# A change to a kernel

A Trainium2 kernel in Tile. Each change is traced through the code before it is run; then its result is given, and at the end why.

## The inputs

From the reference program:

~~~python
D_MODEL = 2048
BATCH = 1
SEQ = 512
DEPTH = 1
D_MIX = D_MODEL
POOL_WIDTH = D_MIX // 2
SSM_WIDTH = D_MIX - POOL_WIDTH
POOL_WINDOWS = (2, 4, 8, 16)
N_POOL_GROUPS = len(POOL_WINDOWS)
POOL_GROUP = POOL_WIDTH // N_POOL_GROUPS
SSM_GROUP = 16
N_SSM_GROUPS = SSM_WIDTH // SSM_GROUP
SSM_STATE = 64
PLE_DIM = 256
EPS = 1e-6
DT_MIN = 1e-3
DT_MAX = 1e-1
A_RE_MAX = -1e-4
HEAD_DIM = 128
N_HEADS_TOTAL = D_MODEL // HEAD_DIM
N_HEADS_A = N_HEADS_TOTAL // 2
N_HEADS_B = N_HEADS_TOTAL - N_HEADS_A
DIFF_QK_DIM = HEAD_DIM // 2
WIDTH_A = N_HEADS_A * HEAD_DIM
WIDTH_B = N_HEADS_B * HEAD_DIM
MIX_WIDTH = WIDTH_A + WIDTH_B
IN_PROJ_WIDTH = 3 * WIDTH_A + 3 * WIDTH_B
DILATED_PATTERNS = ((128, 1), (512, 4), (2048, 16))
D_FF = -(-8 * D_MODEL // (3 * 256)) * 256
ROPE_THETA = 10000.0
RMS_EPS = 1e-6
Q_BLOCK = 128
_drawn_inputs = setup_inputs
def setup_inputs(seed=0):
    out = dict(first_inputs(seed))
    for name, value in second_inputs(seed + 1).items():
        if name != "x":
            out[name + "_2"] = value
    return out
def setup_inputs(seed=0):
    import zlib
    import numpy as np
    out = dict(_drawn_inputs(seed))
    spreads = {}
    factors = {'norm_gain': 5.49,
     'pool_scale': 8.0,
     'a_re': 64.0,
     'a_im': 41.984,
     'log_dt': 42.064,
     'b_re': 59.024,
     'b_im': 59.128,
     'c_re': 59.432,
     'c_im': 58.4,
     'final_gain': 2.741,
     'g_pre_attn_2': 3.83,
     'g_out_a_2': 22.126,
     'lambda_k1_2': 4.821,
     'lambda_q2_2': 64.0,
     'lambda_k2_2': 64.0,
     'g_subln_b_2': 24.564,
     'g_post_attn_2': 10.019,
     'g_pre_ffn_2': 2.985,
     'g_post_ffn_2': 11.849,
     'w_ple_gate': 2.99}
    for name, (base, spread) in spreads.items():
        noise = np.random.default_rng([zlib.crc32(name.encode()), seed]).standard_normal(out[name].shape)
        drawn = base * np.exp(spread * noise) if base else spread * noise
        out[name] = __import__('jax').numpy.asarray(drawn.astype(out[name].dtype))
    for name, factor in factors.items():
        out[name] = (out[name] * factor).astype(out[name].dtype)
    return out
~~~

## The kernel

This version passes the check below. Parts that the changes do not touch are left out, as marked.

~~~python
import math
from contextlib import ExitStack
import numpy as np
import concourse.bass as bass
import concourse.tile as tile
from concourse import mybir
from concourse.masks import make_identity
F32 = mybir.dt.float32
F32R = mybir.dt.float32r
I32 = mybir.dt.int32
AF = mybir.ActivationFunctionType
ALU = mybir.AluOpType
MUL, ADD, SUB, MAX = ALU.mult, ALU.add, ALU.subtract, ALU.max
P = 128
S = 512
D = 2048
KT = D // P
DFF = 5632
# ... lines 19 to 21 left out
C2 = float(np.float32(np.round((2 * math.pi - C1) * 2.0**21) / 2.0**21))
C3 = float(np.float32(2 * math.pi - C1 - C2))
# ... lines 24 to 28 left out
class Kernel:
    def __init__(self, ctx, tc, a, out):
        self.tc, self.nc, self.a, self.out = tc, tc.nc, a, out
        pool = lambda name, **kw: ctx.enter_context(tc.tile_pool(name=name, **kw))
        self.cp = pool("cp", bufs=1)
# ... lines 34 to 51 stand in the diff
        wg = m("w_glu")
        for q in range(4):
            add([(wg, q * 256, 256), (wg, 1024 + q * 256, 256)], 0, 8)
        wp = self.a["w_pool"].rearrange("o g c d -> (o g) c d")
        for q in range(2):
            add([(wp[2 * q], 0, 256), (wp[2 * q + 1], 0, 256)], 0, 2)
        for g in range(4):
            add([(m("w_out"), g * S, S)])
        for g in range(4):
            add([(m("w_ple"), g * S, S)], 0, 2)
            add([(m("w_ple_gate"), g * S, S)])
        for g in (2, 3):
            add([(m("w_ple_gate"), g * S, S)])
        for n, (kind, b) in enumerate(self.BATCHES):
            if n == 3:
                add([(w2, 2048 + b * S, S)])
                for c in (b * S, b * S + 256):
                    add([(w2, c, 256), (w2, 1024 + c, 256)])
                continue
            for c in (0, 1024, 0, 1024, 2048)[2 * (n > 0):]:
                c += 3072 if kind == "b" else 0
                half = [(w2, c + b * 256, 256), (w2, c + 512 + b * 256, 256)]
                add(half if c in (3072, 4096) else [(w2, c + b * S, S)])
        order = [b * 4 + h + (8 if kind == "b" else 0) for kind, b in self.BATCHES for h in range(0, 4, 2)]
        for g in (0, 1, 2, 3, 2, 3):
# ... lines 77 to 94 stand in the diff
        steps = list(steps)
        self.sides.append([steps, max(len(steps) / ticks, least), 0])
        return self.sides[-1]
    def tick(self):
        for s in self.sides:
            s[2] += s[1]
            n = math.ceil(s[2] - 1e-9)
            for f in s[0][:n]:
                if f is not None:
                    f()
            s[0], s[2] = s[0][n:], s[2] - n
        self.sides = [s for s in self.sides if s[0]]
    def finish(self, s):
        for f in s[0]:
            if f is not None:
                f()
        s[0] = []
    @staticmethod
    def steps(g, n):
        def rest():
            for _ in g:
                pass
        return [lambda: next(g, None)] * (n - 1) + [rest]
    def name(self, s):
        self.n += 1
        return f"{s}_{self.n}"
    def pair(self, s):
        return self.t4p.tile([P, 2, S], F32R, tag="t4", name=self.name(s))
    def t4(self, s, shape, dt=F32):
        return self.t4p.tile(shape, dt, tag="t4", name=self.name(s))
    def t2(self, s, shape=(P, S)):
# ... lines 126 to 137 stand in the diff
        self.nc.vector.tensor_tensor(o, x, y, op=op)
    def ts(self, o, x, s1, op0, s2=None, op1=None):
        if op1 is None:
            self.nc.vector.tensor_scalar(o, x, s1, None, op0=op0)
        else:
            self.nc.vector.tensor_scalar(o, x, s1, s2, op0=op0, op1=op1)
    def stt(self, o, x, s, y, op0, op1):
        self.nc.vector.scalar_tensor_tensor(o, x, s, y, op0=op0, op1=op1)
    def act(self, o, x, f, **kw):
        self.nc.scalar.activation(o, x, f, **kw)
    def split(self, pr, src):
# ... lines 149 to 182 stand in the diff
        self.prefetch(self.at + 6, self.at + 3)
        self.at += 1
        return self.wts.pop(self.at - 1)
    def gemm(self, x, tok=False, ps=None, half=None, hook=None):
        nc = self.nc
        nk = len(x)
        ps = ps or [self.mm() for _ in range(4)]
        cs = slice(0, S) if half is None else slice(half * 256, half * 256 + 256)
        def dot(i, k, a, hi, lo):
            c = slice(i * P, i * P + P)
            for j, (wt, xi) in enumerate(((hi, 0), (hi, 1), (lo, 0))):
                fl = dict(start=(k == 0 and j == 0), stop=(k == nk - 1 and j == 2))
                if tok:
                    nc.tensor.matmul(ps[i], x[k][:, xi, c], wt[:, a, :], **fl)
                else:
                    nc.tensor.matmul(ps[i][:, cs], wt[:, a, c], x[k][:, xi, cs], **fl)
        for kp in range(0, nk, self.KP):
            hi, lo = self.piece()
            if nk == self.KP:
                for i in range(4):
                    for a in range(self.KP):
                        dot(i, a, a, hi, lo)
            for a in range(self.KP):
                if hook:
                    hook(kp + a)
                if nk > self.KP:
                    for i in range(4):
                        dot(i, kp + a, a, hi, lo)
                self.tick()
        return ps
# ... lines 213 to 216 left out
        for _ in range(3):
# ... lines 218 to 225 left out
    def rsq(self, ss, n, scale=1.0 / D):
# ... lines 227 to 229 left out
    def rows(self, dst, col, n):
        ps = self.aux("rows")
        for b in range(n):
            self.nc.tensor.transpose(ps[:, b * P:(b + 1) * P], col[:, b:b + 1].to_broadcast([P, P]), self.ident)
        self.nc.vector.tensor_copy(dst, ps[:, :n * P])
# ... lines 235 to 245 left out
        self.act(cs, t, AF.Sin, scale=-1.0, bias=self.halfpi[:shape[0]])
    def exp(self, o, x, shape, tag):
        n, r, p = (self.t2(f"{tag}{q}", shape) for q in "nrp")
        b = self.t2p.tile(list(shape), I32, tag="t2", name=self.name(tag))
# ... lines 250 to 256 left out
        for f in (720, 120, 24, 6, 2, 1):
            self.stt(p, p, 1.0 / f, r, ADD, MUL)
# ... lines 259 to 261 left out
    def setup(self):
        nc, a = self.nc, self.a
        self.ident = self.const("ident", [P, P])
        make_identity(nc, self.ident)
        self.ones = self.const("ones", [P, 1])
        nc.gpsimd.memset(self.ones, 1.0)
        self.halfpi = self.const("halfpi", [P, 1])
        nc.gpsimd.memset(self.halfpi, math.pi / 2)
        vecs = self.const("vecs", [P, sum(n for _, n in VECS)])
        nc.sync.dma_start(vecs, a["vecs"])
        self.act(self.const("warm", [P, 1]), self.halfpi, AF.Identity)
# ... lines 273 to 276 left out
    def load_x(self):
        self.xt = []
        for k in range(0, KT, 2):
            t = self.t4("x", [P, 2, S])
# ... lines 281 to 283 left out
            if k < 8:
                self.prefetch(k // 2 + 1, 0)
        self.X = [None] * KT
    def scale_x(self, k):
        raw, g = self.xt[k], self.cols["norm_gain"][:, k:k + 1]
        pr = self.X[k] = self.pair("X")
# ... lines 290 to 296 stand in the diff
        self.colsum(ps, self.ssx)
        yield
        r1 = self.rsq(ps[:, :4], 4)
        yield
        self.r1row = self.row("r1row")
        self.rows(self.r1row, r1, 4)
    def ssm_scalars(self):
        nc, a, c = self.nc, self.a, self.const
        G = 64
        w = self.t4("ssw", [P, 14, G])
        are, aim, dt, lam, mag, ang, sn, cs, den, nre, t = (w[:, i, :] for i in range(11))
        for h in range(2):
            nc.scalar.dma_start(w[h * 64:h * 64 + 64, 0:2, :], a["aT"].rearrange("i n g -> n i g"))
        nc.scalar.dma_start(dt, a["log_dt"].to_broadcast([P, G]))
        yield
        self.exp(dt, dt, [P, G], "edt")
        yield
        self.ts(lam, are, -1e-4, ALU.min)
        self.tt(mag, lam, dt, MUL)
        self.exp(mag, mag, [P, G], "emg")
        yield
# ... lines 318 to 324 stand in the diff
        self.tt(abr, mag, cs, MUL)
        self.tt(abi, mag, sn, MUL)
        self.tt(den, lam, lam, MUL)
        self.tt(t, aim, aim, MUL)
# ... lines 329 to 331 left out
        q = self.q = c("ssq", [P, 2, G])
# ... lines 333 to 340 left out
        self.tt(qi, qi, t, SUB)
        self.tt(qi, qi, den, MUL)
        tmp = self.t4("sstmp", [P, 2, 4, G])
        yield
        for i, n in ((7, 1), (6, 2), (4, 4)):
            src, dst = slice(8 - n, 8), slice(8 - 2 * n, 8 - n)
            br = pr[:, i:i + 1, :].to_broadcast([P, n, G])
            bi = pi[:, i:i + 1, :].to_broadcast([P, n, G])
            t0, t1 = tmp[:, 0, :n, :], tmp[:, 1, :n, :]
            self.tt(t0, pr[:, src, :], br, MUL)
            self.tt(t1, pi[:, src, :], bi, MUL)
            self.tt(pr[:, dst, :], t0, t1, SUB)
            self.tt(t0, pr[:, src, :], bi, MUL)
            self.tt(t1, pi[:, src, :], br, MUL)
            self.tt(pi[:, dst, :], t0, t1, ADD)
        self.pr, self.pi = pr, pi
# ... lines 357 to 363 left out
    def ssm_tables(self):
        nc, a, q = self.nc, self.a, self.q
        G, N, CH = 64, 64, 16
# ... lines 367 to 410 left out
    def ssm_in_steps(self, h):
        nc = self.nc
        if h == 0:
            self.XS = self.bigp.tile([P, 64, 2, 32], F32, tag="big", name="XS")
# ... lines 415 to 448 left out
        steps = [lambda: pw(0)]
# ... lines 450 to 474 left out
    def ssm_out_steps(self):
# ... lines 476 to 481 left out
        def prep(j, h):
            gs = slice(h * 32 + j * 8, h * 32 + j * 8 + 8)
            T = st["T"][h]
# ... lines 485 to 496 left out
        def mm(j, h, g4):
            hp = slice(h * 64, h * 64 + 64)
            T, o, sx = st["T"][h], st["o", j, h], st["sx", j, h]
            ps = self.aux("mm")
            for gg in range(4):
                g = g4 * 4 + gg
                out = ps[hp, gg * P:(gg + 1) * P]
                nc.tensor.matmul(out, self.U[j][:, h, g, :], T[:, :, g, :], start=True, stop=False)
                nc.tensor.matmul(out, sx[:, g, :], o[:, g].rearrange("p i c -> p (i c)"), start=False, stop=True)
            nc.scalar.copy(st["yv", j][hp, :, g4 * 64:(g4 + 1) * 64].rearrange("p i (g c) -> p g i c", g=4),
                           ps[hp, :].rearrange("p (g i c) -> p g i c", g=4, i=8))
        def fin(j, s2):
            if s2 == 0:
                st["gt", j] = self.t4("g", [P, 2, S])
            gt = [st["gt", j][:, h] for h in range(2)]
            ps = self.aux("fin")
            for b in range(4):
                nc.tensor.transpose(ps[:, b * P:(b + 1) * P], st["yv", j][:, 7 - (4 * s2 + b), :], self.ident)
            for h in range(2):
                self.act(chunked(gt[h])[:, 4 * s2:4 * s2 + 4, :],
                         ps.rearrange("p (b h k) -> p b h k", h=2, k=64)[:, :, h, :], AF.Gelu_apprx_tanh)
# ... lines 518 to 520 left out
        steps = [init, lambda: prep(0, 0)]
# ... lines 522 to 543 left out
    def pool_steps(self):
# ... lines 545 to 553 left out
        def load(f):
            st[f] = self.t2("pu")
            nc.sync.dma_start(st[f], self.pin[f * P:(f + 1) * P, :])
        def mean(f):
            w = 2 << (f // 2)
            u = v = st.pop(f)
            two = self.t4("pv", [P, 2, S])
# ... lines 561 to 568 left out
            pr = self.PX[f] = self.pair("pl")
            nc.scalar.copy(chunked(pr[:, 0, :]), natural(v))
            self.tt(chunked(pr[:, 1, :]), natural(v), chunked(pr[:, 0, :].bitcast(F32)), SUB)
        steps = [init, lambda: load(0)]
# ... lines 573 to 577 left out
    def w_pool(self):
        nc = self.nc
        for gp in range(2):
            hi, lo = self.piece()
# ... lines 582 to 595 left out
    def glu(self):
        nc = self.nc
        self.Y = [None] * 16
        for q in range(4):
# ... lines 600 to 603 left out
            for i in range(2):
# ... lines 605 to 610 left out
                self.split(self.Y[8 + f], sg)
    def w_out(self, ada):
        nc = self.nc
        self.H, self.PX = [], []
        def px(k):
            t = self.t2("p")
            nc.sync.dma_start(t, self.a["pT"][k * P:(k + 1) * P, :])
            self.PX.append(self.pair("px"))
            self.split(self.PX[k], t)
        for g in range(4):
            xs = []
            def load(f):
                xs.append(self.t2("hx"))
                nc.sync.dma_start(xs[-1], self.a["xT"][f * P:(f + 1) * P, :])
            load(4 * g)
            load(4 * g + 1)
            if g == 3:
                self.finish(ada)
                self.side([lambda k=k: px(k) for k in range(2)], 8, 0)
            ps = self.gemm(self.Y)
            for i in range(4):
                if i < 2:
                    load(4 * g + i + 2)
                o = self.t2("ho")
                self.tt(natural(o), chunked(ps[i]), chunked(xs[i]), ADD)
                pr = self.pair("H")
                self.split(pr, o)
                self.H.append(pr)
    def ple(self):
        nc, a = self.nc, self.a
        px = self.PX
# ... lines 642 to 649 stand in the diff
                self.act(sgs[i][:, cs], ps[i][:, cs], AF.Sigmoid)
            for i in range(4):
                f = g * 4 + i
                o, sg = self.h2[f][:, cs], sgs[i]
                self.tt(sg[:, cs], pp[i][:, cs], sg[:, cs], MUL)
                self.tt(o, o, sg[:, cs], ADD)
                sq = acc[0] if f == 0 else self.t2("sq")
                self.act(sq[:, cs], o, AF.Square)
                if f == 0:
                    self.ts(acc[1][:, cs], sq[:, cs], fg2[:, f:f + 1], MUL)
                else:
                    self.tt(acc[0][:, cs], acc[0][:, cs], sq[:, cs], ADD)
                    self.stt(acc[1][:, cs], sq[:, cs], fg2[:, f:f + 1], acc[1][:, cs], MUL, ADD)
        def norm(hf):
            cs = slice(hf * 256, hf * 256 + 256)
            ps = self.aux("norm")
            for j in range(2):
                self.colsum(ps[:, 2 * j:2 * j + 2], acc[j], cs)
# ... lines 668 to 677 left out
            self.rows(self.rrow[:, cs], rr, 2)
            yield
            self.rows(self.rxrow[:, cs], y[:, 0:2], 2)
        self.norm1 = norm
        pps = []
        for g in range(4):
# ... lines 684 to 686 left out
            for i in range(4):
# ... lines 688 to 691 left out
                H = self.H[4 * g + i].bitcast(F32)
# ... lines 693 to 707 left out
    def sumsq(self, acc, src, first, cs=slice(0, S), scale=1.0):
# ... lines 709 to 714 left out
    def colsum(self, ps, acc, cs=slice(0, S)):
# ... lines 716 to 725 left out
    def ada_steps(self):
# ... lines 727 to 729 left out
        def load(i):
            if i < 192 and i not in st:
                c, kp = divmod(i, 8)
                st[i] = self.t4("wa", [P, 2, S])
                nc.sync.dma_start(st[i], w[kp * 256:(kp + 1) * 256, c * S:(c + 1) * S].rearrange("(a p) n -> p a n", p=P))
        def step(c, kp):
# ... lines 736 to 739 left out
            acc, t = st["acc", c], st.pop(c * 8 + kp)
# ... lines 741 to 746 left out
        def turn(c):
            t = self.t2("adt")
            nc.vector.transpose(t, st.pop(("acc", c)))
            st["sum", c] = self.small("ada", 16, 2)
            nc.vector.tensor_reduce(st["sum", c], t.rearrange("p (b i) -> p b i", i=32), axis=mybir.AxisListType.X, op=ADD)
        def fin(c):
            ps = self.aux("fin")
            nc.tensor.matmul(ps[:32, :16], self.quads, st.pop(("sum", c)), start=True, stop=True)
            m = self.mod[:, 4 * c:4 * c + 4]
            for b in range(4):
                nc.vector.tensor_copy(m[b * 32:b * 32 + 32, :], ps[:32, :16].rearrange("p (r b) -> p b r", b=4)[:, b])
            self.tt(m, m, self.cols["b_ada_2"][:, 4 * c:4 * c + 4], ADD)
        def part(c0, c1):
            steps = []
# ... lines 761 to 769 left out
    def mod_begin(self, dst, x, rrow, gain, i):
        co = self.const("como", [P, 16])
# ... lines 772 to 775 left out
    def mod_step(self, k, hf):
        dst, x, rrow, co, sh = self.modding
        cs = slice(hf * 256, hf * 256 + 256)
        t, pr = self.t2("md", [P, 256]), dst[k]
# ... lines 780 to 782 left out
    def attn_tables(self):
        nc, a = self.nc, self.a
        big = self.bigp.tile([P, 8, S], F32, tag="big", name="tab")
# ... lines 786 to 789 left out
        pos = self.t2p.tile([P, S], I32, tag="t2", name="pos")
        nc.gpsimd.dma_start(pos, a["positions_2"].to_broadcast([P, S]))
        nc.vector.tensor_copy(posf, pos)
        for i, (cs, sn) in enumerate(((cosA, sinA), (cosB, sinB))):
# ... lines 794 to 800 left out
        yi = self.t2p.tile([P, S], I32, tag="t2", name="yi")
# ... lines 802 to 834 left out
        ps = self.gemm(x)
# ... lines 836 to 852 left out
        ps = self.gemm(x, tok=True)
# ... lines 854 to 857 left out
    def probs(self, q, k, i, msk, scale, den=None):
        nc = self.nc
        n = (i + 1) * P
        ps = self.aux("probs")
# ... lines 862 to 867 left out
        self.act(p, p, AF.Exp, scale=scale, bias=m, **kw)
        return p
    def small(self, s, n=1, bufs=8):
        return self.cp.tile([P, n], F32, tag="sm" + s, bufs=bufs, name=self.name(s))
    def head_steps(self, kind, qs, ks, v, h, gain, f):
# ... lines 873 to 892 left out
        def turn(i):
            p = st.pop(("p", i))
            pt = self.aux("turn")
            for b in range(i + 1):
                nc.tensor.transpose(pt[:, b * P:(b + 1) * P], p[:, b * P:(b + 1) * P], self.ident)
            st["pT", i] = self.t2("pT", [P, (i + 1) * P])
            nc.scalar.copy(st["pT", i], pt[:, :(i + 1) * P])
        def mix(i):
# ... lines 901 to 905 left out
            junk = self.t2("oq", [P, P])
# ... lines 907 to 909 left out
            den, ss, os = st["den"], st["ss"], st["os"]
# ... lines 911 to 931 left out
    def attn_steps(self, kind, b, heads, q, k, v):
# ... lines 933 to 941 left out
        steps = []
# ... lines 943 to 947 left out
    def attention(self):
# ... lines 949 to 951 left out
        self.order = [b * 4 + h + (8 if kind == "b" else 0) for kind, b in self.BATCHES for h in range(4)]
        self.M = [None] * KT
# ... lines 954 to 959 left out
        def load(f):
            t = self.t2("ml")
            nc.sync.dma_start(t, self.mixd[f * P:(f + 1) * P, :])
            self.M[f] = self.pair("M")
            self.split(self.M[f], t)
        s = self.side(self.norm_steps(self.norm1(1), 1), 32)
        q, k = self.qk(), self.qk()
        for hf in range(2):
            cs = slice(hf * 256, hf * 256 + 256)
            for o in (q, k):
                ps = self.gemm(x, half=hf)
                for i in range(4):
                    nc.scalar.copy(o[i][:, cs], ps[i][:, cs])
            if hf == 0:
                self.finish(s)
        self.side([lambda f=f: x1(f) for f in range(KT)], 40)
        self.adas = self.side(self.ada(12, 20), 165, 0)
        s = None
        for n, (kind, b) in enumerate(self.BATCHES):
            t = (cosB, sinB, 32) if kind == "b" else (cosA, sinA, 64)
            if n == 3:
                break
            if n == 0:
                self.side(self.rope(q, *t) + self.rope(k, *t), 10)
            else:
                q, r = self.project(x, *t)
                self.side(r, 10)
                k, r = self.project(x, *t)
                self.side(r, 10)
            v = self.values(x)
            if s:
                self.finish(s)
            s = self.side(self.attn_steps(kind, b, range(4), q, k, v), (47, 47, 31)[n])
        v = self.values(x)
        qk, r = self.project(x, *t)
        self.finish(s)
        self.keep = True
        self.side([None] * 2 + [lambda f=f: load(f) for f in self.order[:12]], 14)
        s = self.side(r + self.attn_steps(kind, b, (0, 1), qk[:2], qk[2:], v), 16)
        qk, r = self.project(x, *t)
        self.finish(s)
# ... lines 1001 to 1010 stand in the diff
            for i in range(4):
                o = mo[4 * g + i]
                (nc.vector.tensor_copy if i % 2 else nc.scalar.copy)(o[:, cs], ps[i][:, cs])
                self.sumsq(acc[0], o, 4 * g + i == 0, cs)
        def row(dst, acc, cs):
            ps = self.aux("row")
            self.colsum(ps, acc, cs)
            yield
            r = self.rsq(ps[:, :2], 2)
            yield
            self.rows(dst[:, cs], r, 2)
        xr = {}
        def load(f, cs):
            if f < KT:
                xr[f] = self.t2("xr", [P, 2, 256])
                nc.sync.dma_start(xr[f], self.x1d[f * P:(f + 2) * P, cs].rearrange("(f p) n -> p f n", p=P))
        def add(f, cs):
            o = mo[f][:, cs]
            self.stt(o, o, co[:, f:f + 1], prow[:, cs], MUL, MUL)
            self.tt(o, o, xr[f // 2 * 2][:, f % 2], ADD)
            self.sumsq(acc[1], mo[f], f == 0, cs)
        def chain(hf):
            cs = slice(hf * 256, hf * 256 + 256)
            g1, g2 = row(prow, acc[0], cs), row(frow, acc[1], cs)
            n1, n2 = lambda: next(g1, None), lambda: next(g2, None)
            st = [lambda: load(0, cs), None, n1, None, None, lambda: (n1(), n1())]
            st += [lambda f=f: (load(f + 2, cs), add(f, cs), add(f + 1, cs)) for f in range(0, KT, 2)]
            st += [None] * 4 + [n2] + [None] * 2 + [lambda: (n2(), n2())]
            return st + [lambda k=k: self.mod_step(k, hf) for k in range(KT)]
        for g in range(4):
            for i in range(2):
                t = self.t4("mo", [P, 2, S])
                mo += [t[:, 0, :], t[:, 1, :]]
            if g < 2:
                evict(g, self.gemm(M), slice(0, S))
            else:
                evict(g, self.gemm(M, half=0), slice(0, 256))
        self.finish(self.adas)
        self.tt(co, self.mod[:, 32:48], self.cols["g_post_attn_2"], MUL)
        F = self.M
        self.mod_begin(F, mo, frow, ("g_pre_ffn_2",), 3)
        s = self.side(chain(0), 32)
        for g in (2, 3):
# ... lines 1054 to 1066 stand in the diff
            for i in range(4):
                nc.tensor.transpose(ps[:, i * P:(i + 1) * P], mo[4 * q + i][:, b * P:(b + 1) * P], self.ident)
# ... lines 1069 to 1142 stand in the diff
    "w_down_2",
]
VECS = [
    ("norm_gain", 16), ("pool_scale", 8), ("final_gain", 16), ("g_pre_attn_2", 16), ("g_post_attn_2", 16),
    ("g_pre_ffn_2", 16), ("g_post_ffn_2", 16), ("c_2", 16), ("b_ada_2", 96), ("g_out_a_2", 1), ("g_subln_b_2", 1),
]
def layouts(a):
    r = {n: a[n] for n in INS}
    r["xT"] = a["x"][0].reshape(64, 8, D).transpose(2, 1, 0).reshape(D, S)
    r["pT"] = a["p"][0, 0].T
    r["vecs"] = np.concatenate([a[n].reshape(-1, P) for n, _ in VECS]).T
    r["aT"] = np.stack([a["a_re"][0].T, a["a_im"][0].T])
# ... lines 1155 to 1162 left out
def body(ctx, tc, a, out, dbg=None):
    K = Kernel(ctx, tc, a, out)
    K.dbg = dbg
    with tc.manual_schedule(engines=ORDERED):
        blocks(K, a, dbg)
ORDERED = {mybir.EngineType.PE}
class Lazy:
    def __init__(self, tiles, order):
        self.tiles, self.order = tiles, order
    def __len__(self):
        return len(self.order)
    def __getitem__(self, k):
        return self.tiles[self.order[k]]
def blocks(K, a, dbg):
    K.setup()
    K.load_x()
    with K.tc.manual_schedule(engines={mybir.EngineType.Activation, mybir.EngineType.DVE}):
# ... lines 1180 to 1184 left out
    K.ud = [K.dram(f"ud{f}", [8, 16 * 512]) for f in range(8)]
# ... lines 1186 to 1191 left out
    ps = K.gemm(K.X, hook=lambda k: K.scale_x(k + 4) if k + 4 < KT else None)
    first = [K.t2("u") for _ in range(4)]
    for i in range(4):
        K.nc.scalar.copy(first[i], ps[i])
    with K.tc.high_priority():
        next(norm, None)
    K.finish(s)
    out, halve = K.ssm_out_steps()
    K.side([lambda: next(norm, None)] + [lambda i=i: put(i, first[i], first[i]) for i in range(4)], 5)
    ssm = K.side([None] + K.steps(K.ssm_tables(), 5) + [None] * 4 + K.ssm_in_steps(0) + K.ssm_in_steps(1)
                 + out[:1] + K.ssm_scan_steps() + out[1:], 111)
    ps = K.gemm(K.X)
    for i in range(4):
        put(4 + i, K.t2("u"), ps[i])
    K.pin, K.pgate, K.sgate = (K.dram(n, [1024, S]) for n in ("pin", "pgate", "sgate"))
    K.ada_setup()
    K.ada = K.ada_steps()
    ada = K.side(K.ada(0, 5), 96, 0)
# ... lines 1210 to 1212 left out
    K.finish(ssm)
    K.finish(ada)
    for f in halve:
        f()
    K.side(K.pool_steps(), 30)
    K.glu()
    K.w_pool()
    K.side([None] * 24 + [x for f in K.steps(K.attn_tables(), 7) for x in (f, None, None, None, None)], 90)
    ada = K.side(K.ada(5, 9), 48, 0)
    K.w_out(ada)
    ada = K.side(K.ada(9, 12), 60, 0)
# ... lines 1224 to 1230 stand in the diff
    nc = bacc.Bacc("TRN2", target_bir_lowering=False, num_devices=1)
    arrays, aps = {}, {}
    for n, v in layouts({n: np.asarray(v) for n, v in inputs.items()}).items():
        arrays[f"in_{n}_dram"] = v
        aps[n] = nc.dram_tensor(f"in_{n}_dram", v.shape, mybir.dt.from_np(v.dtype), kind="ExternalInput").ap()
    out = nc.dram_tensor("out_0_dram", (1, S, D), F32, kind="ExternalOutput").ap()
    with tile.TileContext(nc) as tc, ExitStack() as ctx:
        body(ctx, tc, aps, out)
    return run_bass_kernel_spmd(nc, [arrays], core_ids=[0]).results[0]["out_0_dram"]
~~~

## The check

Each version is built for the chip and then run in the instruction-level simulator with its race detector on. The run must end, and the outputs must be finite and agree with the reference within bounds. A version can fail by a data race, a semaphore race, a deadlock, NaN or inf, wrong values, a read of memory that it has not written, or a refusal by the build. The simulator fills memory that was never written with NaN and refuses most reads of bytes that still belong to an earlier tile. Tile gives a tile its slot at its first write; tiles of one tag take their slots in the order in which the code first writes them, while other ready work may be reordered; a deadlock over slots is found when the kernel is built. The race detector takes semaphore waits and drains, with what follows from them, as order. Queue order serves between TensorE's matmuls and transposes, except in the row-tile case below; on another engine it does not order a compute instruction's write after an earlier compute instruction's read, whatever the distance. It also counts as data races, when nothing orders them, two engines on one PSUM bank and 32-partition quadrant, reads included; two matmuls from different row tiles of one tiling mode into one bank and quadrant; and two Pool instructions in which different Q7 cores both read or both write the same 16 partitions, the cores being counted from each operand's start partition. A wait on an engine's compute instruction covers its earlier compute instructions. Most reads of SBUF or PSUM bytes last written under another tensor's name are refused, padding included.

## Change 1, to the kernel above

~~~diff
--- before.py
+++ after.py
@@ -34,18 +34,21 @@
         self.wp = pool("wp", bufs=1)
         self.t4p = pool("t4p", bufs=30)
         self.t2p = pool("t2p", bufs=8)
-        self.bigp = pool("bigp", bufs=1)
+        self.low = ExitStack()
+        self.rowp = self.low.enter_context(tc.tile_pool(name="rowp", bufs=1))
+        self.bigp = self.low.enter_context(tc.tile_pool(name="bigp", bufs=1))
         self.mmp = pool("mmp", bufs=5, space=bass.MemoryType.PSUM)
         self.auxp = pool("auxp", bufs=3, space=bass.MemoryType.PSUM)
         self.dp = pool("dp", bufs=1, space=bass.MemoryType.DRAM)
         self.n = 0
         self.sides = []
+        self.ctx = ctx
         self.make_plan()
     def make_plan(self):
         m = lambda n: self.a[n].rearrange("o k n -> (o k) n")
         win, w2 = m("w_in"), m("w_in_2")
         groups = []
-        add = lambda segs, k0=0, nk=KT: groups.append((segs, k0, nk))
+        add = lambda segs, k0=0, nk=KT: groups.append((segs, range(k0, k0 + nk, self.KP)))
         for c0 in (2048, 0, 1024, 3072):
             for g in range(2):
                 add([(win, c0 + g * S, S)])
@@ -77,18 +80,18 @@
             for k in order:
                 add([(m("w_out_2"), g * S, S)], k, 2)
         g2, u2, d2 = m("w_gate_2"), m("w_up_2"), m("w_down_2")
-        for kind, n in self.FFN:
-            if kind == "u":
-                add([(g2, n * 256, 256), (u2, n * 256, 256)])
-            else:
-                for q in range(4):
-                    add([(d2, q * S, S)], 4 * n, 4)
-        self.pieces = [(segs, k0 + k) for segs, k0, nk in groups for k in range(0, nk, self.KP)]
+        for n in (0, 1, 0, 1, *range(2, self.NS)):
+            add([(g2, n * 256, 256), (u2, n * 256, 256)])
+        for n in range(self.NS, self.NU):
+            groups.append((((g2, n * 256), (u2, n * 256)), range(-8, 0)))
+        for q in range(4):
+            groups.append(([(d2, q * S, S)], self.down_order(q)))
+        self.pieces = [(segs, k) for segs, ks in groups for k in ks]
         self.at = self.loaded = self.halved = 0
         self.raw, self.wts = {}, {}
-    FFN = [("u", 0), ("u", 1)] * 2
-    for _n in range(11):
-        FFN += [("u", 2 * _n + 2), ("d", _n), ("u", 2 * _n + 3)] if _n < 10 else [("d", _n)]
+    NU, NS, STAY = DFF // 256, 22, 6
+    def down_order(self, q):
+        return range(0, DFF // P, 2) if q % 2 == 0 else range(DFF // P - 2, -1, -2)
     KP = 2
     BATCHES = (("b", 0), ("b", 1), ("a", 0), ("a", 1))
     def side(self, steps, ticks, least=1):
@@ -126,12 +129,14 @@
         return self.t2p.tile(list(shape), F32, tag="t2", name=self.name(s))
     def const(self, s, shape, dt=F32):
         return self.cp.tile(list(shape), dt, tag=s, name=self.name(s))
+    def wide(self, s, shape=(P, S)):
+        return self.rowp.tile(list(shape), F32, tag=s, name=self.name(s))
     def mm(self):
         return self.mmp.tile([P, S], F32, tag="mm", name=self.name("mm"))
     def aux(self, s):
         return self.auxp.tile([P, S], F32, tag="aux", name=self.name(s))
     def row(self, s):
-        return self.cp.tile([P, S], F32, tag="row", name=self.name(s))
+        return self.rowp.tile([P, S], F32, tag="row", name=self.name(s))
     def dram(self, s, shape):
         return self.dp.tile(list(shape), F32, tag=s, name=s)
     def tt(self, o, x, y, op):
@@ -149,34 +154,68 @@
         self.nc.scalar.copy(pr[:, 0, :], src)
         self.tt(pr[:, 1, :], src, pr[:, 0, :].bitcast(F32), SUB)
     def prefetch(self, nload, nsplit):
+        while self.loaded < min(nload, len(self.pieces)):
+            self.load()
+        while self.halved < min(nsplit, len(self.pieces)):
+            for f in self.halve_steps():
+                f()
+    def load(self):
         nc, KP = self.nc, self.KP
-        while self.loaded < min(nload, len(self.pieces)):
-            segs, k0 = self.pieces[self.loaded]
-            raw = self.wp.tile([P, KP, S], F32, tag="raw", bufs=4, name=self.name("raw"))
-            o = 0
+        segs, k0 = self.pieces[self.loaded]
+        raw = self.wp.tile([P, KP, S], F32, tag="raw", bufs=4, name=self.name("raw"))
+        o = 0
+        if k0 < 0:
+            v = raw.rearrange("p w (b c) -> p w b c", b=4)
+            for i, (w, c0) in enumerate(segs):
+                rows = lambda k: slice(k * P, k * P + P)
+                nc.sync.dma_start(v[:, i, 0:2], w[rows(k0 + 8), c0:c0 + 256].rearrange("p (b c) -> p b c", b=2))
+                nc.sync.dma_start(v[:, i, 3], w[rows(k0 + 16), c0:c0 + P])
+                nc.sync.dma_start(v[:, i, 2], w[rows(k0 + 16), c0 + P:c0 + 256])
+        else:
             for w, c0, n in segs:
                 for k in self.parts(self.loaded):
                     nc.sync.dma_start(raw[:, k, o:o + n], w[(k0 + k.start) * P:(k0 + k.stop) * P, c0:c0 + n]
                                       .rearrange("(a p) n -> p a n", p=P))
                 o += n
-            self.raw[self.loaded] = raw
-            self.loaded += 1
-        while self.halved < min(nsplit, len(self.pieces)):
-            raw = self.raw.pop(self.halved)
-            if self.halved < len(self.pieces) - 8:
-                hi = self.wp.tile([P, KP, S], F32R, tag="whi", bufs=3, name=self.name("whi"))
-                lo = self.wp.tile([P, KP, S], F32R, tag="wlo", bufs=3, name=self.name("wlo"))
-            else:
-                hi, lo = self.pair("whi"), self.pair("wlo")
-            for k in self.parts(self.halved):
+        self.raw[self.loaded] = raw
+        self.loaded += 1
+    def halve_steps(self):
+        nc, KP, n = self.nc, self.KP, self.halved
+        raw, k0 = self.raw.pop(n), self.pieces[n][1]
+        self.halved += 1
+        if n < len(self.pieces) - 1:
+            hi = self.wp.tile([P, KP, S], F32R, tag="whi", bufs=3, name=self.name("whi"))
+            lo = self.wp.tile([P, KP, S], F32R, tag="wlo", bufs=3, name=self.name("wlo"))
+        else:
+            hi, lo = self.pair("whi"), self.pair("wlo")
+        if k0 < 0:
+            return self.halve_sums(n, raw, hi, lo)
+        def plain():
+            for k in self.parts(n):
                 h, l, r = hi[:, k], lo[:, k], raw[:, k]
-                if self.halved < 2 * KT // KP:
+                if n < 2 * KT // KP:
                     h, l = (t.rearrange("p a (f c g) -> p (a f) c g", f=4, c=16) for t in (h, l))
                     r = r.rearrange("p a (f g c) -> p (a f) c g", f=4, c=16)
                 nc.scalar.copy(h, r)
                 self.tt(l, r, h.bitcast(F32), SUB)
-            self.wts[self.halved] = (hi, lo)
-            self.halved += 1
+        self.wts[n] = (hi, lo)
+        return [plain]
+    def halve_sums(self, n, raw, hi, lo):
+        nc = self.nc
+        t = self.sp.tile([P, 2, 3, P], F32, tag="T", bufs=2, name=self.name("T"))
+        th, tl = (self.sp.tile([P, 2, 3, P], F32R, tag=g, bufs=3, name=self.name(g)) for g in ("thi", "tlo"))
+        v, hv, lv = (x.rearrange("p w (b c) -> p w b c", b=4) for x in (raw, hi, lo))
+        b = lambda i: v[:, :, i]
+        def one():
+            self.tt(t[:, :, 0], b(0), b(1), ADD)
+            self.tt(b(1), b(1), b(2), ADD)
+            nc.scalar.copy(hv, v)
+        def two():
+            self.tt(t[:, :, 1], t[:, :, 0], b(2), ADD)
+            self.tt(t[:, :, 2], t[:, :, 1], b(3), ADD)
+            nc.scalar.copy(th, t)
+        self.wts[n] = (hv, lv, th, tl)
+        return [one, two, lambda: self.tt(lv, v, hv.bitcast(F32), SUB), lambda: self.tt(tl, t, th.bitcast(F32), SUB)]
     def parts(self, n):
         return [slice(k, k + 1) for k in range(self.KP)] if n == 0 else [slice(0, self.KP)]
     def piece(self):
@@ -290,7 +329,7 @@
         self.act(pr[:, 0, :], raw, AF.Identity, scale=g)
         self.stt(pr[:, 1, :], raw, g, pr[:, 0, :].bitcast(F32), MUL, SUB)
         if k == 0:
-            self.ssx = self.const("rxrow", [P, S])
+            self.ssx = self.wide("rxrow")
         self.sumsq(self.ssx, raw, k == 0)
     def norm_x(self):
         ps = self.aux("norm_x")
@@ -318,7 +357,7 @@
         self.tt(ang, aim, dt, MUL)
         self.trig(sn, cs, ang, [P, G], "sst")
         yield
-        pr, pi = c("acc1", [P, 9, G]), c("acc2", [P, 9, G])
+        pr, pi = self.wide("acc1", [P, 9, G]), self.wide("acc2", [P, 9, G])
         abr, abi = pr[:, 7, :], pi[:, 7, :]
         nc.vector.memset(pr[:, 8, :], 1.0)
         nc.vector.memset(pi[:, 8, :], 0.0)
@@ -642,8 +681,8 @@
         self.h2 = []
         fg2 = self.const("fg2", [P, 16])
         self.tt(fg2, self.cols["final_gain"], self.cols["final_gain"], MUL)
-        acc = [self.const("acc1", [P, S]), self.const("acc2", [P, S])]
-        self.rrow, self.rxrow = self.row("rrow"), self.const("rxrow", [P, S])
+        acc = [self.wide("acc1"), self.wide("acc2")]
+        self.rrow, self.rxrow = self.row("rrow"), self.wide("rxrow")
         def evict(g, ps, pp, cs):
             sgs = [self.t2("sg") for _ in range(4)]
             for i in range(4):
@@ -1001,10 +1040,10 @@
         self.side(r + self.attn_steps(kind, b, (2, 3), [0, 0] + qk[:2], [0, 0] + qk[2:], v), 11)
         self.modding = self.H = None
     def w_out2(self):
-        nc, a = self.nc, self.a
+        nc, a, tc = self.nc, self.a, self.tc
         mo = []
-        acc = [self.const("acc1", [P, S]), self.const("acc2", [P, S])]
-        prow, frow = self.row("rrow"), self.const("rxrow", [P, S])
+        acc = [self.wide("acc1"), self.wide("acc2")]
+        prow, frow = self.row("rrow"), self.wide("rxrow")
         co = self.const("cogt", [P, 16])
         M = Lazy(self.M, self.order)
         def evict(g, ps, cs):
@@ -1054,13 +1093,11 @@
             evict(g, self.gemm(M, half=1), slice(256, S))
         self.finish(s)
         s = self.side(chain(1), 32)
-        us = {}
+        self.us = [self.dram(f"us{n}", [256, S]) for n in range(self.NU)]
         for n in range(2):
-            us[n] = self.up(self.gemm(F, half=0), slice(0, 256))
+            self.up(n, self.gemm(F, half=0), slice(0, 256))
         self.finish(s)
-        for n in range(2):
-            self.up(self.gemm(F, half=1), slice(256, S), us[n])
-        self.F, self.M = F, None
+        self.low.close()
         self.x2d = self.dram("x2d", [S, D])
         def turn(b, q):
             ps = self.aux("turn")
@@ -1069,74 +1106,206 @@
             t = self.t2("xo")
             nc.scalar.copy(t, ps)
             nc.sync.dma_start(self.x2d[b * P:(b + 1) * P, q * S:(q + 1) * S], t)
-        self.side([lambda b=b, q=q: turn(b, q) for q in range(4) for b in range(4)], 16)
-        return us
-    def up(self, ps, cs=slice(0, S), us=None):
-        us = us or [self.pair("u") for _ in range(2)]
+        s = self.side([lambda b=b, q=q: turn(b, q) for q in range(4) for b in range(4)], 16)
+        self.F, self.M = F, None
+        if self.NS < self.NU:
+            self.sp = self.ctx.enter_context(tc.tile_pool(name="sp", bufs=1, reuse_waits="tile"))
+            self.C = [None] * 8
+            self.side([None] * 8 + [x for k in range(4) for x in (lambda k=k: self.sums(k), *[None] * 5)], 32)
+        for n in range(2):
+            self.up(n, self.gemm(F, half=1), slice(256, S))
+        self.finish(s)
+        for n in range(2, self.NS):
+            hook = None
+            if n == self.NS - 1 < self.NU - 1:
+                hook = lambda k: self.sums(k // 2 + 1) if k in (6, 8, 10, 12) else None
+            self.up(n, self.gemm(F, hook=hook))
+    def up(self, n, ps, cs=slice(0, S)):
         for i in range(2):
             t = self.t2("u")
             self.act(t[:, cs], ps[i][:, cs], AF.Silu)
             self.tt(t[:, cs], t[:, cs], ps[2 + i][:, cs], MUL)
-            self.nc.scalar.copy(us[i][:, 0, cs], t[:, cs])
-            self.tt(us[i][:, 1, cs], t[:, cs], us[i][:, 0, cs].bitcast(F32), SUB)
-        return us
-    def ffn(self, us):
-        nc = self.nc
-        f, r, x2 = [], [None] * 4, {}
+            self.nc.gpsimd.dma_start(self.us[n][i * P:(i + 1) * P, cs], t[:, cs])
+    def sums(self, k):
+        nc = self.nc
+        A, B = self.F[k], self.F[k + 8]
+        x, y = self.t2("sa"), self.t2("sb")
+        for t, pr in ((x, A), (y, B)):
+            v = pr.bitcast(F32)
+            self.tt(t, v[:, 0, :], v[:, 1, :], ADD)
+        s, r = self.t2("s12", (P, 2, 256)), self.t2("s34", (P, 2, 256))
+        self.tt(s[:, 0], y[:, 256:], x[:, 256:], SUB)
+        self.tt(s[:, 1], s[:, 0], x[:, :256], ADD)
+        self.tt(r[:, 0], x[:, :256], x[:, 256:], SUB)
+        self.tt(r[:, 1], s[:, 1], y[:, :256], SUB)
+        s12 = self.t4("s12", [P, 2, 2, 256], F32R)
+        if k % 2 == 0:
+            self.s3 = self.t4("s3", [P, 2, 2, 256], F32R)
+            if k < 4:
+                self.s4 = self.t4("s4", [P, 2, 2, 256], F32R)
+        s3 = self.s3[:, k % 2]
+        s4 = self.s4[:, k % 2] if k < 4 else A[:, :, 256:]
+        for pr, src in ((s12, s), (s3, r[:, 0]), (s4, r[:, 1])):
+            nc.scalar.copy(pr[:, 0], src)
+            self.tt(pr[:, 1], src, pr[:, 0].bitcast(F32), SUB)
+        op = lambda t: (t[:, 0], t[:, 1])
+        self.C[k] = (op(A[:, :, :256]), op(s12[:, :, 1]), op(B[:, :, :256]), op(s3), op(s12[:, :, 0]), op(s4),
+                     op(B[:, :, 256:]))
+    RIGHT = ((0, 0), (1, 1), (0, 3), (0, 1), (1, 0), (0, 2), (1, 2))
+    def seven(self, n, todo, after):
+        nc = self.nc
+        ps = [(self.mm if j < 5 else lambda: self.aux("p7"))().rearrange("p (w t) -> p w t", w=2) for j in range(7)]
+        c, v, w = (self.t2(x, (P, 2, 256)) for x in ("c1", "cv", "cw"))
+        out = [self.t2(f"c{x}", (P, 2, 256)) for x in (11, 22, 12, 21)]
+        ev = {
+            0: lambda: nc.scalar.copy(c, ps[0]),
+            1: lambda: self.tt(v, ps[1], c, SUB),
+            2: lambda: self.tt(out[0], ps[2], c, ADD),
+            3: lambda: self.tt(w, v, ps[3], SUB),
+            4: lambda: (self.tt(out[1], w, ps[4], SUB), self.tt(v, v, ps[4], SUB)),
+            5: lambda: self.tt(out[2], v, ps[5], SUB),
+            6: lambda: self.tt(out[3], ps[6], w, SUB),
+        }
+        def fin(j, tile, half):
+            o = out[j]
+            self.act(o[:, 0], o[:, 0], AF.Silu)
+            self.tt(o[:, 0], o[:, 0], o[:, 1], MUL)
+            nc.gpsimd.dma_start(self.us[n][tile * P:(tile + 1) * P, half * 256:half * 256 + 256], o[:, 0])
+        rest = [ev[4], ev[5], ev[6], lambda: fin(0, 0, 0), lambda: fin(1, 1, 1), lambda: fin(2, 1, 0),
+                lambda: fin(3, 0, 1)]
+        for k in range(8):
+            W = self.take()
+            steps = self.ahead() + [lambda: None] * 4
+            plan = {0: steps[0], 1: steps[1], 3: steps[2], 5: steps[3]}
+            for j, (part, slot) in enumerate(self.RIGHT):
+                hi, lo = W[2 * part:2 * part + 2]
+                for s in range(2):
+                    for i, (wt, xi) in enumerate(((hi, 0), (hi, 1), (lo, 0))):
+                        nc.tensor.matmul(ps[j][:, s], wt[:, s, slot], self.C[k][j][xi],
+                                         start=(k == 0 and s == 0 and i == 0), stop=(k == 7 and s == 1 and i == 2))
+                if k == 7 and j == 0:
+                    ev[0]()
+                if j in plan:
+                    plan[j]()
+                if k == 7 and 1 <= j <= 3:
+                    ev[j]()
+                if todo and (k > 0 or j > 0):
+                    todo.pop(0)()
+            for f in after.get(k, ()):
+                f()
+            self.tick()
+        return rest
+    def take(self):
+        while self.halved <= self.at:
+            self.prefetch(0, self.halved + 1)
+        self.at += 1
+        return self.wts.pop(self.at - 1)
+    def ahead(self):
+        self.prefetch(self.at + 5, 0)
+        return self.halve_steps() if self.halved < self.at + 2 else []
+    def ffn(self):
+        nc = self.nc
+        f, x2, us = [None] * 8, {}, {}
         fv = lambda b, q: f[b * 2 + q // 2][:, q % 2, :]
         out = self.out.rearrange("o s d -> (o s) d")
-        def down(n, us):
-            if n == 0:
-                f.extend(self.t4("f", [P, 2, S]) for _ in range(8))
-            for q in range(4):
-                ps = self.gemm(us, tok=True)
-                for b in range(4):
-                    if n == 0:
-                        nc.vector.tensor_copy(fv(b, q), ps[b])
-                    else:
-                        self.tt(fv(b, q), fv(b, q), ps[b], ADD)
+        order = [(q, k // 2) for q in range(4) for k in self.down_order(q)]
+        raws, ready = {}, [0, 0]
+        NU, R = self.NU, self.STAY
+        def fetch(nload, nsplit):
+            while ready[0] < min(nload, len(order)):
+                i = ready[0]
+                if i < NU or i % NU >= R:
+                    u = order[i][1]
+                    raws[i] = [self.t2("ur") for _ in range(2)]
+                    for j in range(2):
+                        nc.sync.dma_start(raws[i][j], self.us[u][j * P:(j + 1) * P, :])
+                ready[0] += 1
+            while ready[1] < min(nsplit, len(order)):
+                i = ready[1]
+                if i in raws:
+                    us[i] = [self.pair("u") for _ in range(2)]
+                    for pr, src in zip(us[i], raws.pop(i)):
+                        self.split(pr, src)
+                else:
+                    us[i] = us[i // NU * NU - 1 - i % NU]
+                ready[1] += 1
+        if self.NS < NU:
+            with self.tc.manual_schedule(engines={mybir.EngineType.Activation, mybir.EngineType.DVE}):
+                todo = []
+                for n in range(self.NS, NU):
+                    after = {}
+                    if n == NU - 1:
+                        after = {k: [lambda k=k: fetch(k - 4, k - 5)] for k in (5, 6, 7)}
+                    todo = self.seven(n, todo, after)
+                for g in todo:
+                    g()
+        self.F = self.C = None
         def gain():
             co = self.const("cogf", [P, 16])
             self.tt(co, self.mod[:, 80:96], self.cols["g_post_ffn_2"], MUL)
-            self.G = self.bigp.tile([P, 4, S], F32, tag="big", name="G")
+            self.G = [self.t4("G", [P, 2, S]) for _ in range(2)]
             for q in range(4):
-                self.rows(self.G[:, q, :], co[:, 4 * q:4 * q + 4], 4)
+                self.rows(self.G[q // 2][:, q % 2], co[:, 4 * q:4 * q + 4], 4)
                 yield
-        def x2_load(b, q):
-            x2[b, q] = self.t2("x2")
-            nc.sync.dma_start(x2[b, q], self.x2d[b * P:(b + 1) * P, q * S:(q + 1) * S])
-        ada = self.side([None] * 20 + self.ada(20, 24), 200)
-        for kind, n in self.FFN[4:-1]:
-            if kind == "u":
-                us[n] = self.up(self.gemm(self.F))
-            else:
-                down(n, us.pop(2 * n) + us.pop(2 * n + 1))
-            if n == 12 and kind == "u":
+        ss = self.const("ssf", [P, 4, 4])
+        def square(b, q):
+            junk = self.t2("fq")
+            self.act(junk, fv(b, q), AF.Square, accum_out=ss[:, b, q:q + 1])
+        def scale(b, q):
+            self.tt(fv(b, q), fv(b, q), self.G[q // 2][:, q % 2], MUL)
+        def x2_load(b):
+            x2[b] = [self.t4("x2", [P, 2, S]) for _ in range(2)]
+            for h in range(2):
+                nc.sync.dma_start(x2[b][h].rearrange("p a n -> p (a n)"), self.x2d[b * P:(b + 1) * P, h * 1024:h * 1024 + 1024])
+        ada = self.side([None] * 4 + self.ada(20, 24), 80)
+        i = 0
+        for q in range(4):
+            if q % 2 == 0:
+                for b in range(4):
+                    f[b * 2 + q // 2] = self.t4("f", [P, 2, S])
+            ps = [self.mm() for _ in range(4)]
+            tail = 4 if q == 3 else 0
+            if q == 3:
+                self.side([lambda b=b: x2_load(b) for b in range(4)], 20, 0)
+            for n in range(NU - tail):
+                fetch(i + 4, i + 2)
+                hi, lo = self.piece()
+                u, k0 = us.pop(i) if i % NU < NU - R or q == 3 else us[i], order[i][1]
+                for a in range(2):
+                    for b in range(4):
+                        for j, (xi, wt) in enumerate(((0, hi), (1, hi), (0, lo))):
+                            nc.tensor.matmul(ps[b], u[a][:, xi, b * P:(b + 1) * P], wt[:, a, :],
+                                             start=(n == a == j == 0), stop=(n == NU - 1 and a == 1 and j == 2))
+                    self.tick()
+                i += 1
+            if q == 3:
+                break
+            for b in range(4):
+                nc.vector.tensor_copy(fv(b, q), ps[b])
+            self.side([None] * 2 + [lambda b=b, q=q: square(b, q) for b in range(4)], 12)
+            if q == 1:
                 self.finish(ada)
-                self.side(self.steps(gain(), 5), 10)
-        self.F = None
-        us = us.pop(20) + us.pop(21)
-        w = [[self.piece() for _ in range(2)] for _ in range(4)]
-        ss = self.const("ssf", [P, 4, 4])
+                self.side(self.steps(gain(), 5) + [lambda b=b, q=q: scale(b, q) for q in range(2) for b in range(4)], 30)
+            if q == 2:
+                self.side([None] * 4 + [lambda b=b: scale(b, 2) for b in range(4)], 20)
+        fetch(i + 4, i + 4)
+        w = [self.piece() for _ in range(4)]
+        u = [us.pop(i + n) for n in range(4)]
         for b in range(4):
-            for q in range(4):
-                x2_load(b, q)
-                ps = self.mm()
-                for k in range(4):
-                    hi, lo = w[q][k // 2]
-                    for j, (xi, wt) in enumerate(((0, hi), (1, hi), (0, lo))):
-                        nc.tensor.matmul(ps, us[k][:, xi, b * P:(b + 1) * P], wt[:, k % 2, :],
-                                         start=(k == 0 and j == 0), stop=(k == 3 and j == 2))
-                self.tt(fv(b, q), fv(b, q), ps, ADD)
-                junk = self.t4("fq", [P, S])
-                self.act(junk, fv(b, q), AF.Square, accum_out=ss[:, b, q:q + 1])
-                self.tt(fv(b, q), fv(b, q), self.G[:, q, :], MUL)
+            for n in range(4):
+                for a in range(2):
+                    for j, (xi, h) in enumerate(((0, 0), (1, 0), (0, 1))):
+                        nc.tensor.matmul(ps[b], u[n][a][:, xi, b * P:(b + 1) * P], w[n][h][:, a, :],
+                                         start=False, stop=(n == 3 and a == 1 and j == 2))
+            junk = self.t2("fq")
+            self.act(junk, ps[b], AF.Square, accum_out=ss[:, b, 3:4])
+            self.tt(fv(b, 3), ps[b], self.G[1][:, 1], MUL)
             s1 = self.small("s", 1)
             nc.vector.tensor_reduce(s1, ss[:, b], axis=mybir.AxisListType.X, op=ADD)
             r = self.rsq(s1, 1)
-            for q in range(4):
-                self.stt(x2[b, q], fv(b, q), r, x2[b, q], MUL, ADD)
-                nc.sync.dma_start(out[b * P:(b + 1) * P, q * S:(q + 1) * S], x2[b, q])
+            for h in range(2):
+                self.stt(x2[b][h], f[2 * b + h], r, x2[b][h], MUL, ADD)
+                nc.sync.dma_start(out[b * P:(b + 1) * P, h * 1024:h * 1024 + 1024], x2[b][h].rearrange("p a n -> p (a n)"))
 INS = [
     "w_in", "w_pool", "log_dt", "d_skip", "w_glu", "w_out", "w_ple", "w_ple_gate", "positions_2", "w_ada_2",
     "w_in_2", "lambda_q1_2", "lambda_k1_2", "lambda_q2_2", "lambda_k2_2", "w_out_2", "w_gate_2", "w_up_2",
@@ -1224,7 +1393,8 @@
     K.ple()
     K.finish(ada)
     K.attention()
-    K.ffn(K.w_out2())
+    K.w_out2()
+    K.ffn()
 def kernel(**inputs):
     import concourse.bacc as bacc
     from concourse.bass_utils import run_bass_kernel_spmd
~~~

### Trace

1. Hunks in order.
 - Init: `rowp` and `bigp` go on a private `low` stack; `ctx` is kept; groups become (segs, range).
 - Plan: up groups are 0,1,0,1,2.., then four down groups over all of DFF. `NU, NS, STAY = DFF // 256, 22, 6`.
 - `wide`/`row`: `rxrow`, `acc1`, `acc2` and tag `row` move from `cp` to `rowp`.
 - Prefetch is split into `load` and `halve_steps`; `halve_sums` is new.
 - `w_out2`: `us` goes to DRAM, `low.close()` is added, and a `sums` side is conditional.
 - `up` writes DRAM through gpsimd. `sums`, `seven`, `take`, `ahead` are new.
 - `ffn`: PSUM accumulates over all K per column group q; `u` tiles reload through t2 and t4; `G`, `x2`, `f` are in t4; the tail takes four pieces.
 - Caller: `K.w_out2(); K.ffn()`.

2. Which branch runs? DFF is 5632, so NU = 5632 // 256 = 22 and NS = 22. `if self.NS < self.NU` is false, `range(self.NS, self.NU)` is empty, and the hook condition 21 < 21 is false. So `sums`, `seven`, `halve_sums` and pool `sp` never execute, and no piece has k0 < 0. `self.F = self.C = None` merely assigns.

3. Do pieces match their consumers? The up order (0,1,0,1,2..21) is consumed by half=0 for n=0,1, half=1 for n=0,1, then 2..21: equal. Down: q even gives k0 = 0,2..42, q odd 42..0. `order` uses the same `down_order(q)` with k//2. For i=0, u=0 and k0=0; for i=22, u=21 and k0=42; i=43 gives u=0. Row a of the piece is (2u+a)·128, and `us[u][j*P:...]` holds DFF rows u·256+j·128. These agree.

4. Does `halve_steps` keep the old indices? `n` is captured before `self.halved += 1`; `parts(n)`, `n < 2*KT//KP` and `self.wts[n]` use it, and the loop calls `f()` at once. Raw slots: `piece` loads to at+6 while halved is at+2, so raws at+2..at+5, four of four. `whi` at, at+1, at+2: three of three.

5. The tail holds four pieces, at L-4..L-1. The first three are in the `whi` and `wlo` slots; index L-1 fails `n < len(self.pieces) - 1` and takes two t4 pairs. Nothing needs a fourth `whi`, so there is no slot cycle.

6. Does anything touch `rowp` or `bigp` after `self.low.close()`? `prow`, `frow` and `acc` are used in `chain` and `mod_step`; `self.finish(s)` runs chain(1) out just before the close. Later `turn` uses `ident`, in `cp`, and `mo`, in t4. `gain` now builds `G` in t4, not in big. The cos/sin tables serve attention sides whose 11 and 16 ticks end during the w_out2 gemms. No SBUF pool opens after the close. The PSUM and DRAM pools opened after `bigp` stay open; whether the builder wants a global last-in-first-out order, the Trainium skill does not say. They lie in other memories, so this stays as residual risk. SBUF space is the old tags moved, plus nothing.

7. Is every `us` byte written before it is read? n=0,1 write cols 0:256 in the first pass and 256:512 in the second; n≥2 write all of S. Each reads only `t[:, cs]`, which ACT and DVE have just written. Loads in `fetch` depend on those DRAM writes through tile tracking. The gpsimd DMA has equal dtypes, so nothing illegal.

8. `fetch` by hand. Trip 0: `fetch(4, 2)` loads u0..u3, eight t2 tiles, exactly 8 slots, all waiting only for older tiles; then it splits 0 and 1. Steady: raws i+1, i+2 plus the new i+3 make six, then one split frees two. Trip 21: ready[1] reaches 23, with i=22 not in raws, so `us[22] = us[21]`; key 21 survives because 21%22=21 is not below 16. i=27 takes key 16, also kept. i=28 has 28%22=6, so it loads u=15, and `order[28]` is k=30, u=15. i=44 takes key 43, u=0, and q=2 starts at 0. i=66 takes 65, u=21. All correct.

9. t4 count against 30. During w_out2: F 16 plus mo 8. q0/q1: kept 12, in flight 4 to 6, f 4, the ada loads few: under 27. q2: the same with G 2, and f to 8 at its end. Start of q3: f 8, G 2, kept 12, x2 2 = 24; x2 adds two every five ticks while trips release two every two ticks. Tail: f 8, G 2, x2 8, u 8, last weights 2 = 28. It fits, and each wait is on earlier code.

10. PSUM: `start=(n == a == j == 0)` is a chained comparison, true once per bank and q. For q=3 the loop ends at n=17 with no stop; the tail goes on with start=False and ends with stop at n=3, a=1, j=2. K is 18+4 = 22 trips. Four tiles are in four banks; a new q needs the copies `nc.vector.tensor_copy(fv(b, q), ps[b])`, traced beforehand. The ACT Square and the DVE multiply both read `ps[b]`, the kind of pair the PSUM page calls a collision, but they are in one tensor, which Tile serialises; the following matmuls go to another bank.

11. Side ordering. q=1: squares at ticks 3..6 (least 1); the gain side takes 5 ticks, then scale q0 at 6..9 and q1 at 10..13, so squares precede scaling. q=2: squares 3..6, scales 5..8, and `square(b)` at 3+b precedes `scale(b)` at 5+b. q=0 squares finish early in q1. `ss[:, b, 0:3]` is full well before the tail, since q3 has 36 ticks. `finish(ada)` precedes `gain`, so `mod[:, 80:96]` exists; c=20..23 gives exactly 80..95.

12. Tail values: `fv(b, 3)` is f[2b+1][:,1], multiplied by `G[1][:, 1]`, which is q=3. `x2[b][h]` covers columns h·1024+a·512, the same as f[2b+h] half a. `r` is [P,1]. x2 loads come at ticks 1, 6, 11, 16, and `x2d` was finished by `self.finish(s)` in w_out2. The lambdas bind b and q by default, and `fetch` has its own i.

13. Stationary and moving operands in the down loop are both F32R, `u[a][:, xi, 128]` by `wt[:, a, :]` of 512 columns: one bank, legal. The three products hi·hi, lo·hi, hi·lo match the earlier scheme.

14. Weighing: no race, slot cycle, stale read or index fault follows from the printed lines. The riskiest new access is the reuse `us[i] = us[i // NU * NU - 1 - i % NU]`, closed by the pop condition `i % NU < NU - R or q == 3`. Closing the `low` pools early is second, closed by `self.finish(s)` before it, with a small doubt about the builder's pool order. The forecast is that the version passes.

Verdict before the run: it passes the check (chance of passing: 83 in 100).

### Result

The version passed the check.

## Why change 1 passed

A near version deadlocked:

~~~text
DeadlockException: Deadlock detected!
Tile wlo_4374_26477 (needed by I-26479, InstTensorTensor from kernel.py::143) is waiting for a slot of tag 't4' of pool 't4p' (bufs=30); all of that tag's slots are held by G_4104_24899, f_3744_22968, f_3745_22969, f_3746_22970, f_3747_22971, f_4091_24870, f_4092_24871, f_4093_24872, f_4094_24873, u_4361_26420, u_4362_26421, u_4367_26458, u_4368_26459, u_4369_26464, u_4370_26465, u_4371_26470, u_4372_26471, whi_4357_26388, whi_4363_26426, whi_4373_26476, wlo_4358_26389, wlo_4364_26427, x2_4247_25768, x2_4248_25769, x2_4259_25854, x2_4260_25855, x2_4278_25956, x2_4279_25957, x2_4294_26052, x2_4 [cut]
[cut]
~~~

From that version to this one:

~~~diff
--- before.py
+++ after.py
@@ -184,5 +184,5 @@
         raw, k0 = self.raw.pop(n), self.pieces[n][1]
         self.halved += 1
-        if n < len(self.pieces) - 4:
+        if n < len(self.pieces) - 1:
             hi = self.wp.tile([P, KP, S], F32R, tag="whi", bufs=3, name=self.name("whi"))
             lo = self.wp.tile([P, KP, S], F32R, tag="wlo", bufs=3, name=self.name("wlo"))
@@ -1250,5 +1250,5 @@
         ss = self.const("ssf", [P, 4, 4])
         def square(b, q):
-            junk = self.t4("fq", [P, S])
+            junk = self.t2("fq")
             self.act(junk, fv(b, q), AF.Square, accum_out=ss[:, b, q:q + 1])
         def scale(b, q):
@@ -1298,5 +1298,5 @@
                         nc.tensor.matmul(ps[b], u[n][a][:, xi, b * P:(b + 1) * P], w[n][h][:, a, :],
                                          start=False, stop=(n == 3 and a == 1 and j == 2))
-            junk = self.t4("fq", [P, S])
+            junk = self.t2("fq")
             self.act(junk, ps[b], AF.Square, accum_out=ss[:, b, 3:4])
             self.tt(fv(b, 3), ps[b], self.G[1][:, 1], MUL)
~~~

The tail of `ffn` was the likeliest place to break. Its loop has `b` outermost, so the first tail bank needs all four weight pieces while all eight `u` tiles stay live for `b = 3`.

In tag `t4` (30 slots) the tail holds 8 `f`, 8 `x2`, 8 `u` and one `G`. `self.G[0]` has its last reader in the `q == 1` scaling, and the message lists only `G_4104_24899`. That makes 25.

The line `if n < len(self.pieces) - 1:` sends only the last piece's `whi` and `wlo` to `t4`, giving 27. The three pieces before it use the three `whi` and three `wlo` slots of `wp`.

The near version's `- 4` put all four pieces, eight tiles, in `t4`: a demand of 33. The message shows 25 plus `whi_4357_26388`, `wlo_4358_26389`, `whi_4363_26426`, `wlo_4364_26427` and `whi_4373_26476`, which fill all 30. `wlo_4374_26477`, the third piece's low half, then waits. The held tiles are needed by tail work that cannot finish until all four pieces exist.

The deciding rule, simultaneous live tiles of a tag must fit its `bufs`, comes from the code and the message. The build found the deadlock, so no program would reach a chip.

The trace in hindsight. The forecast was right. Steps 5 and 9 decided it: three tail pieces in `wp`, one in `t4`, then the `t4` count.

Step 9 is false in "Start of q3: f 8, G 2, kept 12, x2 2 = 24" and in "f 8, G 2, x2 8, u 8, last weights 2 = 28". By then only one `G` tile is live, because the last reader of `self.G[0]` is in the `q == 1` scaling. The values are 23 and 27, and both still fit in 30.

Step 6 left open whether closing `self.low` before the PSUM and DRAM pools is accepted; the pass settles that for this builder. Step 6 is also false in saying that the 16-tick attention side ends during the `w_out2` gemms: `attention` runs it out with `self.finish(s)` before it returns. Only the 11-tick side reaches those gemms, so the conclusion holds.

To carry over. When a tail loop needs several weight pieces at once, count every tile of the tag live at its first iteration, leaving out tiles past their last reader, and compare the total with `bufs` before choosing which pieces share that tag.
